# A change to a kernel

A Trainium2 kernel in Tile. Each change is traced through the code before it is run; then its result is given, and at the end why.

## The inputs

From the reference program:

~~~python
D_MODEL = 1024
BATCH = 1
SEQ = 256
DEPTH = 2
HEAD_DIM = 64
ROPE_THETA = 10000.0
A_Q_HEADS = 8
A_KV_HEADS = 2
A_WINDOW = 128
A_BLOCK = 128
B_Q_HEADS = 8
B_Q_RANK = 256
B_IDX_HEADS = 8
B_IDX_DIM = HEAD_DIM
B_TOPK_MAX = 256
B_QBLOCK = 128
C_HEADS = 16
C_BLOCK = 256
C_TOPK = 3
C_QCHUNK = 16
D_FF = 4 * D_MODEL
N_EVEN = (DEPTH + 1) // 2
N_ODD = DEPTH // 2
DN_ALPHA = (2 * DEPTH) ** 0.25
DN_BETA = (8 * DEPTH) ** -0.25
LN_EPS = 1e-5
RMS_EPS = 1e-6
AB_WIDTHS = (A_Q_HEADS * HEAD_DIM, A_KV_HEADS * HEAD_DIM, A_KV_HEADS * HEAD_DIM,
             B_Q_RANK, HEAD_DIM, HEAD_DIM, B_IDX_DIM, B_IDX_HEADS)
AB_IN_WIDTH = sum(AB_WIDTHS)
AB_MIX_WIDTH = (A_Q_HEADS + B_Q_HEADS) * HEAD_DIM
C_WIDTH = C_HEADS * HEAD_DIM
N_A_LAYERS = DEPTH // 2
N_B_LAYERS = DEPTH - N_A_LAYERS
HGRN_EXPAND = 128
HGRN_HEADS = D_MODEL // HGRN_EXPAND
HGRN_DK = HGRN_EXPAND
HGRN_DV = D_MODEL // HGRN_HEADS
HGRN_CHUNK = 64
MLA_HEADS = 16
MLA_NOPE = 128
MLA_ROPE = 64
MLA_V = 128
def setup_inputs(seed=0):
    out = dict(first_inputs(seed))
    for name, value in second_inputs(seed + 1).items():
        if name != "x":
            out[name + "_2"] = value
    return out
def setup_inputs(seed=0):
    import zlib
    import numpy as np
    out = dict(_drawn_inputs(seed))
    spreads = {}
    factors = {'ab_q_norm': 8.0,
     'ab_sinks': 6.295,
     'hgrn_norm_2': 3.351,
     'hgrn_g_norm_2': 4.693,
     'mla_norm_2': 8.0,
     'mla_q_norm_2': 8.0,
     'kv_in_norm_2': 8.0,
     'kv_norm_2': 8.0,
     'final_norm_2': 8.807,
     'mlp_norm_2': 4.258}
    for name, (base, spread) in spreads.items():
        noise = np.random.default_rng([zlib.crc32(name.encode()), seed]).standard_normal(out[name].shape)
        drawn = base * np.exp(spread * noise) if base else spread * noise
        out[name] = __import__('jax').numpy.asarray(drawn.astype(out[name].dtype))
    for name, factor in factors.items():
        out[name] = (out[name] * factor).astype(out[name].dtype)
    return out
~~~

## The kernel

This version passes the check below. Parts that the changes do not touch are left out, as marked.

~~~python
import math
from contextlib import ExitStack
import concourse.bass as bass
import concourse.tile as tile
from concourse import mybir
DT = mybir.dt
F32 = DT.float32
F32R = DT.float32r
BF16 = DT.bfloat16
U8 = DT.uint8
I32 = DT.int32
AF = mybir.ActivationFunctionType
ALU = mybir.AluOpType
AX = mybir.AxisListType
PSUM = bass.MemoryType.PSUM
D = 1024
KT = 8
ALPHA = 4.0 ** 0.25
LN_EPS = 1e-5
RMS_EPS = 1e-6
NEG = -1e30
FILL = -3e38
NTOP = 64
COLS = {}
# ... lines 25 to 36 stand in the diff
                  ("dup", 128)]:
    CST[_name] = (_n, _k)
    _n += _k
NCST = _n
NEARLY = CST["rope2"][0]
class Weights:
    def __init__(self, hi, lo, cuts):
        self.hi, self.lo, self.cuts = hi, lo, cuts
# ... lines 45 to 56 left out
        self.tiles, self.cut = tiles, cut
# ... lines 58 to 61 left out
class Stream:
    def __init__(self, kb, load_ahead):
        self.kb = kb
        self.items = []
        self.index = {}
# ... lines 67 to 71 left out
        self.raw = {}
        self.held, self.behind = (), ()
        self.extra = set()
    def hold(self, key, a, b, behind):
        i = self.index[key]
        self.held, self.behind = range(i + a, i + b), [x.ins if hasattr(x, "ins") else x for x in behind]
    def add(self, key, src, cols, cuts=None, gains=None, fn=None, step=512, f32=False, extra=False):
        self.index[key] = len(self.items)
        self.items.append((key, src, cols, gains, fn, step, cuts, f32))
        if extra:
            self.extra.add(key)
    def _load_to(self, i):
        kb = self.kb
        while self.nload <= min(i, len(self.items) - 1):
            key, src, cols = self.items[self.nload][:3]
# ... lines 87 to 93 left out
            raw = kb.pw.tile([128, 2048], F32, tag="raw", name=f"raw_{self.nload}", bufs=kb.RAW)
# ... lines 95 to 97 left out
    def _pieces(self, i):
        kb = self.kb
        nc = kb.nc
        key, src, cols, gains, fn, step, cuts, f32 = self.items[i]
        raw = self.raw.pop(i)
# ... lines 103 to 115 left out
        for a, b, g in gains:
            def pc(a=a, b=b, g=g):
                i, s = w.at(slice(a, b))
                if i == len(his):
                    pool, n = (kb.pw2, 2) if key in self.extra else (kb.pw, kb.HL)
                    his.append(pool.tile([128, kb.HW], F32R, tag="whi", name=kb.nm("whi"), bufs=n))
                    los.append(pool.tile([128, kb.HW], F32R, tag="wlo", name=kb.nm("wlo"), bufs=n))
                hi, lo = his[i][:, s], los[i][:, s]
                if g is None:
                    nc.scalar.activation(hi, raw[:, a:b], AF.Copy)
                    nc.vector.tensor_tensor(lo, raw[:, a:b], hi.bitcast(F32), op=ALU.subtract)
                else:
                    nc.scalar.activation(hi, raw[:, a:b], AF.Identity, scale=g)
                    nc.vector.scalar_tensor_tensor(lo, raw[:, a:b], g, hi.bitcast(F32),
                                                   op0=ALU.mult, op1=ALU.subtract)
# ... lines 131 to 151 left out
    def need(self, i):
        while self.nsplit <= i or (self.nsplit == i + 1 and self.queue):
            self.pump(1)
# ... lines 155 to 158 left out
class Kern:
    RAW = 4
    HW = 1024
# ... lines 162 to 170 left out
    def nm(self, s):
        self.uid += 1
        return f"{s}_{self.uid}"
    def ps(self, tag="scr", dtype=F32, shape=None):
        bufs = {"acc": 4, "scr": 2, "o": 2}[tag]
        return self.pp.tile([128, 512], dtype, tag=tag, name=self.nm(tag), bufs=bufs)
    def col(self, name, k=0, n=1):
        o, _ = COLS[name]
        return self.cols[:, o + k:o + k + n]
# ... lines 180 to 182 left out
        mm(ps, xh, wh, start=start, stop=False)
        mm(ps, xh, wl, start=False, stop=False)
        mm(ps, xl, wh, start=False, stop=stop)
# ... lines 186 to 193 left out
        mm(ps, wh, xh, start=start, stop=False)
        mm(ps, wh, xl, start=False, stop=False)
        mm(ps, wl, xh, start=False, stop=stop)
# ... lines 197 to 202 left out
    def small(self, n=1, tag=None, bufs=8):
        return self.psm.tile([128, n], F32, tag=tag or f"sm{n}", name=self.nm("sm"), bufs=bufs)
    def tm(self, name):
        return self.px.tile([128, 1024], F32, tag="tm", name=self.nm(name), bufs=8)
    def split_evac(self, hi, lo, ps, gain=None):
# ... lines 208 to 232 left out
            f = self.px.tile([128, 4, 128], F32, tag="w512", name=self.nm("aff"), bufs=4)
# ... lines 234 to 239 left out
    def setup(self):
        tc, nc, ctx, A = self.tc, self.nc, self.ctx, self.aps
        E = ctx.enter_context
        self.pc = E(tc.tile_pool(name="pc", bufs=1))
        self.pw = E(tc.tile_pool(name="pw", bufs=1))
        self.px = E(tc.tile_pool(name="px", bufs=1))
        self.psm = E(tc.tile_pool(name="psm", bufs=1))
        self.pp = E(tc.tile_pool(name="pp", bufs=1, space=PSUM))
        pc = self.pc
# ... lines 249 to 258 left out
        self.ident = c("ident")
# ... lines 260 to 263 left out
        self.sink = pc.tile([128, 8], F32, tag="sink", name="sink")
        self.mhalf = pc.tile([128, 8], F32, tag="mhalf", name="mhalf")
        nc.gpsimd.memset(self.mhalf, -0.5)
        self.ones = pc.tile([128, 128], F32, tag="ones", name="ones")
        nc.gpsimd.memset(self.ones, 1.0)
    def setup_late(self):
        nc, A, pc, c = self.nc, self.aps, self.pc, self.c
# ... lines 271 to 287 left out
    def rope1_tables(self):
        nc, pc = self.nc, self.pc
# ... lines 290 to 299 left out
        k = self.px.tile([128, 2, 32], F32, tag="rp", name="rk", bufs=6)
        nc.vector.tensor_scalar(k, ang, 1.0 / tp, MAGIC, op0=ALU.mult, op1=ALU.add)
        k2 = self.px.tile([128, 2, 32], F32, tag="rp", name="rk2", bufs=6)
        nc.vector.tensor_scalar(k2, k, -MAGIC, None, op0=ALU.add)
        r = ang
        for cc in (C1, C2, C3):
            r2 = self.px.tile([128, 2, 32], F32, tag="rp", name=self.nm("rr"), bufs=6)
# ... lines 307 to 309 left out
        rc = self.px.tile([128, 2, 2, 32], F32, tag="rpc", name="rc", bufs=1)
        nc.vector.tensor_scalar(rc[:, :, 1, :], r, PI, -PI, op0=ALU.min, op1=ALU.max)
        q = self.px.tile([128, 2, 32], F32, tag="rp", name="rq", bufs=6)
        nc.vector.tensor_scalar(q, r, math.pi / 2, None, op0=ALU.add)
        w = self.px.tile([128, 2, 32], F32, tag="rp", name="rw", bufs=6)
        nc.vector.tensor_scalar(w, q, math.pi, -tp, op0=ALU.is_gt, op1=ALU.mult)
        w2 = self.px.tile([128, 2, 32], F32, tag="rp", name="rw2", bufs=6)
        nc.vector.tensor_tensor(w2, q, w, op=ALU.add)
        nc.vector.tensor_scalar(rc[:, :, 0, :], w2, PI, -PI, op0=ALU.min, op1=ALU.max)
        sc = self.px.tile([128, 2, 2, 32], F32, tag="rpc2", name="sc", bufs=1)
        nc.scalar.activation(sc.rearrange("p a b c -> p (a b c)"), rc.rearrange("p a b c -> p (a b c)"), AF.Sin)
        tab = pc.tile([128, 2, 2, 2, 32], F32, tag="rtab", name="rtab")
# ... lines 322 to 328 left out
    def rope(self, out, src, nh, cos, sin):
        nc = self.nc
        a = self.px.tile([128, nh * 64], F32, tag="w512", name=self.nm("rpa"), bufs=4)
        b = self.px.tile([128, nh * 64], F32, tag="w512", name=self.nm("rpb"), bufs=4)
# ... lines 333 to 335 left out
        nc.vector.tensor_tensor(a3, s3, cos[:, None, :].to_broadcast([128, nh, 64]), op=ALU.mult)
        nc.vector.tensor_tensor(b3[:, :, 0:32], s3[:, :, 32:64],
                                sin[:, None, 0:32].to_broadcast([128, nh, 32]), op=ALU.mult)
        nc.vector.tensor_tensor(b3[:, :, 32:64], s3[:, :, 0:32],
                                sin[:, None, 32:64].to_broadcast([128, nh, 32]), op=ALU.mult)
        nc.vector.tensor_tensor(out, a, b, op=ALU.add)
    def ada_begin(self, i):
        acc = self.pc.tile([128, 24], F32, tag=f"adaacc{i}", name=f"adaacc{i}")
        mod = self.pc.tile([128, 24], F32, tag=f"adamod{i}", name=f"adamod{i}")
        return acc, mod
    def ada_piece(self, raw, j, acc, n):
        nc = self.nc
        def pc():
            junk = self.p1.tile([128, 1024], BF16, tag="junk", name=self.nm("junk"), bufs=1)
# ... lines 350 to 355 stand in the diff
        d = self.tm("diag").rearrange("p (a b) -> p a b", a=8)
        self.nc.gpsimd.tensor_tensor(d, self.ident[:, None, :].to_broadcast([128, 8, 128]),
                                     cols[:, :, None].to_broadcast([128, 8, 128]), op=ALU.mult)
        return d
    def bcast_diag(self, dst, d):
        nc = self.nc
        for g in range(2):
            p = self.ps("o")
            nc.tensor.matmul(p, self.ones, d[:, 4 * g:4 * g + 4, :].rearrange("p a b -> p (a b)"), start=True, stop=True)
            nc.scalar.activation(dst[:, g * 512:(g + 1) * 512], p, AF.Copy, scale=1.0 / ALPHA)
    def attn_scores(self, t, heads, qk, mask, scale, sink=None, norm_act=False):
        nc = self.nc
        nh = len(heads)
        nk = 512 // nh
        s = self.ps()
        nc.tensor.matmul(s, self.identb, mask, start=True, stop=False)
        ops = qk(heads, t, nk)
        for i, (j, n, q, k) in enumerate(ops):
            o = s[:, j * nk:(j + n) * nk]
            if n == 2:
                o = o.rearrange("p (a b) -> p a b", a=2)
            nc.tensor.matmul(o, q, k, start=False, stop=(i == len(ops) - 1))
        mx = self.small(nh, tag="mx")
        nc.vector.tensor_reduce(mx, s.rearrange("p (h k) -> p h k", h=nh), axis=AX.X, op=ALU.max)
        ng = self.small(nh, tag="ng")
        if sink is None:
            nc.vector.tensor_scalar(ng, mx, -scale, None, op0=ALU.mult)
        else:
            m = self.small(nh, tag="mxs")
            nc.vector.scalar_tensor_tensor(m, mx, scale, sink, op0=ALU.mult, op1=ALU.max)
            nc.vector.tensor_scalar(ng, m, -1.0, None, op0=ALU.mult)
        pt = self.pa.tile([128, 512], F32, tag="pt", name=self.nm("pt"), bufs=3)
        sm = self.small(nh, tag="sum")
        for j in range(nh):
            nc.scalar.activation(pt[:, j * nk:(j + 1) * nk], s[:, j * nk:(j + 1) * nk], AF.Exp,
                                 scale=scale, bias=ng[:, j:j + 1], accum_out=sm[:, j:j + 1])
        if sink is not None:
            e = self.small(nh, tag="es")
            nc.vector.tensor_tensor(e, sink, ng, op=ALU.add)
            es = self.small(nh, tag="es2")
            nc.scalar.activation(es, e, AF.Exp)
            sm2 = self.small(nh, tag="sum2")
            nc.vector.tensor_tensor(sm2, sm, es, op=ALU.add)
            sm = sm2
        rv = self.small(nh, tag="rv")
        nc.vector.reciprocal(rv, sm)
        for j in range(nh):
            sl = slice(j * nk, (j + 1) * nk)
            if norm_act:
                nc.scalar.activation(pt[:, sl], pt[:, sl], AF.Identity, scale=rv[:, j:j + 1])
            else:
                nc.vector.tensor_scalar(pt[:, sl], pt[:, sl], rv[:, j:j + 1], None, op0=ALU.mult)
        return pt
# ... lines 409 to 416 left out
    def attn_pv(self, t, heads, pT, v, o, split=True):
# ... lines 418 to 448 left out
            tmp = self.px.tile([128, 512], F32, tag="w512", name=self.nm("lnt"), bufs=4)
# ... lines 450 to 456 left out
        nm = self.small(1, tag="nm")
# ... lines 458 to 473 left out
                    nc.vector.tensor_tensor(gs, self.col("ln_g", 24, 8), self.col("hgrn_norm", 0, 8), op=ALU.mult)
                    nc.vector.tensor_tensor(gb, self.col("ln_b", 24, 8), self.col("hgrn_norm", 0, 8), op=ALU.mult)
# ... lines 476 to 508 left out
        nc.vector.tensor_tensor(s, self.col("ln_g", 8 * li, 8), mod[:, 8:16], op=ALU.mult)
        nc.vector.tensor_tensor(b, self.col("ln_b", 8 * li, 8), mod[:, 8:16], op=ALU.mult)
# ... lines 511 to 519 left out
    def mlp_items(self, name, extra=None):
        S, A = self.S, self.aps
# ... lines 522 to 528 left out
    def mlp(self, name, xT, hook=None, head=0):
        nc = self.nc
        xh, xl = xT
        acc = [[self.ps("acc") for _ in range(2)] for _ in range(2)]
# ... lines 533 to 543 left out
        if head:
# ... lines 545 to 552 left out
            for j in range(head):
                p = self.ps("o")
                for t in range(2):
# ... lines 556 to 559 left out
                    for ft in range(2):
                        nc.tensor.transpose(p[:, ft * 256 + t * 128:ft * 256 + t * 128 + 128],
                                            f[:, ft * 128:ft * 128 + 128], self.ident)
                hp[j] = p
        for j in range(16):
# ... lines 565 to 574 left out
            for ft in range(2):
                for kt in range(KT):
                    c = slice(kt * 256 + ft * 128, kt * 256 + ft * 128 + 128)
                    self.mmB(p[:, ft * 256:ft * 256 + 256], wt, c, xh[:, kt, :], xl[:, kt, :],
                             kt == 0, kt == KT - 1)
# ... lines 580 to 594 left out
        for j in (14, 15):
            wt = self.S.get((name, 2, j))
            for kt in range(2):
                parts.append((lambda t, j=j, kt=kt: tuple(a[:, kt * 256 + t * 128:kt * 256 + t * 128 + 128]
# ... lines 599 to 601 left out
    def mixer_ab(self, gate, early):
        nc, A, S = self.nc, self.aps, self.S
        acc0, mod0 = self.ada0
        for i in range(2):
            sl = slice(i * 512, i * 512 + 512)
            p = self.ps("o")
            nc.tensor.matmul(p, self.ones[0:1, :], self.crow[0:1, sl], start=True, stop=True)
# ... lines 609 to 614 stand in the diff
        cb = self.col("ada_b", 0, 96).rearrange("p (i w k) -> p i w k", i=4, w=3)
        nc.vector.tensor_copy(ab[:, :, 0, :], cb[:, :, 0, :])
        nc.vector.tensor_scalar(ab[:, :, 1:3, :].rearrange("p i w k -> p i (w k)"),
                                cb[:, :, 1:3, :].rearrange("p i w k -> p i (w k)"), 1.0, None, op0=ALU.add)
        m2 = mod0.rearrange("p (w k) -> p w k", w=3)
        a2 = acc0.rearrange("p (w k) -> p w k", w=3)
        b2 = self.adab[:, 0:24].rearrange("p (w k) -> p w k", w=3)
        xT = self.px.tile([128, KT, 256], F32, tag="xTh", name="hT", bufs=1)
        for kt in range(KT):
            if kt == 0:
                self.xtok = []
                for t in range(2):
                    x = self.tm("xt")
                    nc.sync.dma_start(x, A["x"][t * 128:(t + 1) * 128, :])
                    self.xtok.append(x)
                p0 = [self.ps("acc"), self.ps("acc")]
            if kt % 2 == 0:
                xp = self.ps("o")
                for k in range(2):
                    for t in range(2):
                        nc.tensor.transpose(xp[:, k * 256 + t * 128:k * 256 + t * 128 + 128],
                                            self.xtok[t][:, (kt + k) * 128:(kt + k) * 128 + 128], self.ident)
            S.need(S.index[("ada00", kt)])
            nc.vector.tensor_tensor(m2[:, 0:2, kt], a2[:, 0:2, kt], b2[:, 0:2, kt], op=ALU.add)
            nc.scalar.activation(xT[:, kt, :], xp[:, (kt % 2) * 256:(kt % 2) * 256 + 256], AF.Identity,
                                 scale=mod0[:, 8 + kt:9 + kt], bias=mod0[:, kt:kt + 1])
            if kt % 4 == 0:
                wt = S.get(("abin", 0, kt // 4))
            for t in range(2):
                k = kt % 4
                self.mm(p0[t][:, :456], (xT[:, kt, t * 128:t * 128 + 128],), wt, slice(k * 456, k * 456 + 456),
                        kt == 0, kt == KT - 1)
        cqT = self.pa.tile([128, 2, 256], F32, tag="cqT", name="cqT", bufs=1)
        kd, iw, bv, av, akd = [], [], [], [], []
        pT = self.ps("o")
        for t in range(2):
            p = p0[t]
            sq = self.px.tile([128, 256], F32, tag="sqj", name=self.nm("sqj"), bufs=2)
            ss = self.small(1, tag="ss")
            nc.scalar.activation(sq, p[:, 0:256], AF.Square, accum_out=ss)
            rs = self.small(1, tag="rs")
            self.rsqrt(rs, ss, 1.0 / 256, RMS_EPS)
            cn = self.pa.tile([128, 256], F32, tag="cn", name=self.nm("cn"), bufs=2)
            nc.vector.tensor_scalar(cn, p[:, 0:256], rs, None, op0=ALU.mult)
            for kt in range(2):
                nc.tensor.transpose(pT[:, kt * 256 + t * 128:kt * 256 + t * 128 + 128],
                                    cn[:, kt * 128:kt * 128 + 128], self.ident)
        for kt in range(2):
            nc.scalar.activation(cqT[:, kt, :], pT[:, kt * 256:kt * 256 + 256], AF.Identity,
                                 scale=self.col("ab_q_norm", kt))
# ... lines 665 to 668 left out
                p = self.ps(("acc", "scr")[nb])
# ... lines 670 to 720 left out
        self.sel_last = [None, None]
        def index_scores(t):
            nk = 128 * (t + 1)
            nh = 512 // nk
            sc = self.pa.tile([128, 256], F32, tag="isc", name=self.nm("isc"), bufs=2)
            for u in range(8 // nh):
# ... lines 727 to 731 left out
                rl = self.pa.tile([128, 512], F32, tag="pT", name=self.nm("rl"), bufs=2)
# ... lines 733 to 742 left out
        def select(t, sc):
# ... lines 744 to 746 left out
            for r in range(NTOP // 8):
                m8 = self.small(8, tag="m8")
                nc.vector.max(m8, w[:, :nk])
                if r < NTOP // 8 - 1:
                    w2 = self.pa.tile([128, 256], F32, tag="mr", name=self.nm("mr"), bufs=2)
# ... lines 752 to 754 left out
            gt = self.pa.tile([128, 256], F32, tag="sel", name=self.nm("gt"), bufs=4)
            cnt = self.small(1, tag="cnt")
            nc.vector.tensor_scalar(gt[:, :nk], sc[:, :nk], thr, 0.0, op0=ALU.is_gt, op1=ALU.add, accum_out=cnt)
            eq = self.pa.tile([128, 256], F32, tag="sel", name=self.nm("eq"), bufs=4)
            nc.vector.tensor_scalar(eq[:, :nk], sc[:, :nk], thr, None, op0=ALU.is_equal)
            cum = self.pa.tile([128, 256], F32, tag="sel", name=self.nm("cum"), bufs=4)
            nc.vector.tensor_tensor_scan(cum[:, :nk], eq[:, :nk], self.zero[:, :nk], 0.0, op0=ALU.add, op1=ALU.add)
            rem = self.small(1, tag="rem")
# ... lines 763 to 765 left out
            s4 = eq
            nc.vector.tensor_scalar(s4[:, :nk], gt[:, :nk], -1.0, -NEG, op0=ALU.add, op1=ALU.mult)
            nc.vector.tensor_tensor(s4[:, nk - 128:nk], s4[:, nk - 128:nk], self.c("lower"), op=ALU.add)
            mk = self.pa.tile([128, 512], BF16, tag="smask", name=self.nm("smask"), bufs=2)
            self.sel_last[t] = nc.vector.tensor_copy(mk.rearrange("p (h k) -> p h k", k=nk),
                                  s4[:, None, :nk].to_broadcast([128, 512 // nk, nk]))
            smask[t] = mk
        oT = {}
# ... lines 774 to 780 stand in the diff
                self.attn_pv(t, heads, pT, v,
                             lambda h: op[0][half(h), (h // 2) * 128:(h // 2) * 128 + 128])
                if heads[-1] == 7:
                    ts = slice(t * 128, t * 128 + 128)
                    p3 = op[0].rearrange("p (a b) -> p a b", a=4)
                    if base == 1:
                        if base not in oT:
                            oT[base] = [self.px.tile([128, 4, 256], F32R, tag="tm", name=self.nm("oT"), bufs=8)
                                        for _ in range(2)]
                        self.split_evac(oT[base][0][:, :, ts], oT[base][1][:, :, ts], p3)
                    else:
                        if base not in oT:
                            oT[base] = [self.px.tile([128, 4, 256], F32, tag="tm", name=self.nm("oT"), bufs=8)]
                        nc.scalar.activation(oT[base][0][:, :, ts], p3, AF.Copy)
                    done(t)
            return s1, s2
        def units(qT, kT, kidx, mask, v, base, done, sink=None):
            def qk(hs, t, nk):
# ... lines 799 to 801 left out
            for t in range(2):
                nh = 4 if t == 0 else 2
                op = [None]
                for u in range(8 // nh):
                    hs = list(range(u * nh, u * nh + nh))
                    us.append(unit(t, hs, qk, mask[t], 0.125, v, op, base, done,
                                   None if sink is None else self.sink[:, hs[0]:hs[0] + nh]))
            return us
        sc = [index_scores(t) for t in range(2)]
        pq = [self.ps("acc"), self.ps("acc")]
        for c in range(2):
            wt = S.get(("abin", 1, c))
            for t in range(2):
                for k in range(4):
                    x = slice(t * 128, t * 128 + 128)
                    q = 4 * c + k
                    self.mm(pq[t], (xT[:, q, x],), wt, slice(k * 512, k * 512 + 512),
# ... lines 819 to 828 stand in the diff
        def window():
            wt = S.get(("abin", 2, 0))
            pk = self.ps("acc")
            for t in range(2):
                for q in range(KT):
                    x = slice(t * 128, t * 128 + 128)
                    self.mm(pk[:, t * 256:t * 256 + 256], (xT[:, q, x],), wt,
                            slice(q * 256, q * 256 + 256), q == 0, q == KT - 1)
            for t in range(2):
                akd.append(rope_keys(t, pk[:, t * 256:t * 256 + 128], "akd"))
                v_ = self.pa.tile([128, 128], F32, tag="av", name=self.nm("av"), bufs=2)
                nc.scalar.activation(v_, pk[:, t * 256 + 128:t * 256 + 256], AF.Copy)
                av.append(v_)
            keysT(akd, kTa)
            ropeT(pq, aqT, "aq")
        def out_proj(base):
            parts = []
            for kt in range(4):
                if kt % 2 == 0:
                    wt = S.get(("about", 2 * base + kt // 2))
                parts.append((lambda t, kt=kt: tuple(o[:, kt, t * 128:t * 128 + 128] for o in oT[base]), wt, kt % 2))
# ... lines 850 to 855 left out
                            acc[tt][nb] = self.ps("acc")
                        c = slice(k * 1024 + nb * 512, k * 1024 + nb * 512 + 512)
                        self.mm(acc[tt][nb], lhs(tt), wt, c, i == 0, False)
        cm = lambda m: m.rearrange("p a b c -> p (a b c)")
        ua = units(aqT, kTa, lambda h: h // 4, [self.m_c0.rearrange("p a b -> p (a b)"), cm(self.m_w1)],
                   lambda h, b: av[b][:, (h // 4) * 64:(h // 4) * 64 + 64], 0, lambda t: None, sink=self.sink)
        ub = units(bqT, kTb, lambda h: 0, [lambda: smask[0], lambda: smask[1]],
                   lambda h, b: bv[b][:, 0:64], 1, lambda t: None)
# ... lines 864 to 872 stand in the diff
                out_proj(0)
                early(acc)
        self.attention(ub + ua, hook=hook)
        hook(12)
        return acc
    def mixer_c(self, xT, hook=None):
        nc, S = self.nc, self.S
# ... lines 880 to 882 left out
        for i in range(2):
            k = self.pa.tile([128, 2, 2, 256], F32, tag=f"ckT{i}", name=f"ckT{i}")
            nc.gpsimd.memset(k[0:64, :, 1, :], 0.0)
            nc.gpsimd.memset(k[64:128, :, 0, :], 0.0)
            ckT.append(k)
        def half(h):
            return slice(64 * (h % 2), 64 * (h % 2) + 64)
        def project(g):
            qkp = [self.ps("acc"), self.ps("acc")]
            vp = self.ps("acc")
            def qk(c, t, wt):
                for k in range(4):
# ... lines 895 to 897 left out
                    self.mmA(qkp[t], xh[:, kt, x], xl[:, kt, x], wt, w, kt == 0, kt == KT - 1)
            def val(t, wt):
                for kt in range(KT):
                    x = slice(t * 128, t * 128 + 128)
                    w = slice(kt * 256, kt * 256 + 256)
                    self.mmA(vp[:, t * 256:t * 256 + 256], xh[:, kt, x], xl[:, kt, x], wt, w,
                             kt == 0, kt == KT - 1)
            if g == 0:
                ws = [S.get(("cqk", g, c)) for c in range(2)]
                for c in range(2):
                    qk(c, 0, ws[c])
                wv = S.get(("cv", g))
                val(0, wv)
                for c in range(2):
                    qk(c, 1, ws[c])
                val(1, wv)
            else:
                for c in range(2):
                    wt = S.get(("cqk", g, c))
                    for t in range(2):
                        qk(c, t, wt)
# ... lines 919 to 921 left out
            v = self.pa.tile([128, 512], F32, tag="cvs", name=self.nm("cvs"), bufs=2)
# ... lines 923 to 938 left out
        def units(g, qT, kT, v):
            op = [None]
            def qk(hs, t, nk):
# ... lines 942 to 969 left out
        acc = [[self.ps("acc") for _ in range(2)] for _ in range(2)]
# ... lines 971 to 1006 left out
    def add_resid(self, acc, h, t, scale=None):
# ... lines 1008 to 1031 left out
        nc, S = self.nc, self.S
# ... lines 1033 to 1054 left out
            vp = [self.ps("acc"), self.ps("acc")]
# ... lines 1056 to 1080 left out
        acc = [[None, None], [None, None]]
# ... lines 1082 to 1189 left out
                            acc[t][nb] = self.ps("acc")
# ... lines 1191 to 1209 left out
        self.tail(acc, [(lambda t, k=k: tuple(a[:, k * 256 + t * 128:k * 256 + t * 128 + 128] for a in (yh, yl)), wt, k)
                        for k in range(2)], False)
        return acc
    def mixer_mla(self, xT, rstd):
        nc, S = self.nc, self.S
        xh, xl = xT
        pa = self.pa
        lat = [self.ps("acc"), self.ps("acc")]
# ... lines 1218 to 1226 left out
        kp = self.ps("acc")
        for kt in range(KT):
# ... lines 1229 to 1256 left out
                qp = self.ps("acc")
# ... lines 1258 to 1261 left out
                r = self.px.tile([128, 512], F32, tag="w512", name=self.nm("mqr"), bufs=4)
# ... lines 1263 to 1286 left out
                p = self.ps("acc")
# ... lines 1288 to 1301 left out
                    p = self.ps("acc")
# ... lines 1303 to 1311 left out
        def qk(hs, t, nk):
# ... lines 1313 to 1319 left out
        acc = [[None, None], [None, None]]
        scale = 192.0 ** -0.5
# ... lines 1322 to 1335 left out
                            acc[t][nb] = self.ps("acc")
                        c = slice(k * 1024 + nb * 512, k * 1024 + nb * 512 + 512)
                        self.mm(acc[t][nb], lhs(t), wt, c, g == 0 and i == 0, False)
        def mk(g, t, hs):
            def s1():
                m = (self.m_c0.rearrange("p a b -> p (a b)"), self.m_c1.rearrange("p a b c -> p (a b c)"))[t]
                return self.attn_scores(t, hs, qk, m, scale)
            def s2(pT):
                if hs[0] % 4 == 0:
                    state["o"] = self.ps("o")
                    mo = self.px.tile([128, 2, 512], F32R, tag="tm", name=self.nm("mo"), bufs=8)
# ... lines 1347 to 1366 left out
    def schedule_items(self):
        S, A = self.S, self.aps
        self.adas = [self.ada_begin(i) for i in range(4)]
        self.ada0 = self.adas[0]
        acc0, mod0 = self.ada0
        for kt in range(KT):
            def fn(raw, kt=kt):
                return [self.ada_piece(raw, 0, acc0, kt), self.ada_piece(raw, 1, acc0, 8 + kt)]
            S.add(("ada00", kt), A["ada"][kt], 2048, fn=fn)
            if kt % 4 == 0:
                S.add(("abin", 0, kt // 4), A["ab_in0"][kt // 4], 1824, f32=True)
        S.add("uq", A["ab_uq"], 2048, f32=True)
# ... lines 1379 to 1391 stand in the diff
                if j < 8:
                    ps = [self.ada_piece(raw, 0, acc, j), self.ada_piece(raw, 1, acc, 8 + j)]
                else:
                    ps = [self.ada_piece(raw, q, acc, 16 + 2 * (j - 8) + q) for q in range(2)]
                if j == 7:
                    ps.append(lambda: self.ada_bias(mod, acc, i, 0, 16))
                if j == 11:
                    ps.append(lambda: self.ada_bias(mod, acc, i, 16, 24))
                return ps
# ... lines 1401 to 1410 stand in the diff
            ex.setdefault(n + 1 if n < 4 else n - 2, []).append(lambda i=i, j=j: ada(i, j))
        self.mlp_items("m0", ex)
        for g in range(4):
            for c in range(2):
                S.add(("cqk", g, c), A["c_qk"][2 * g + c], 2048)
            S.add(("cv", g), A["c_v"][g], 2048)
            for j in (2 * g, 2 * g + 1):
                ada(3, j)
        for g in range(4):
            S.add(("cout", g), A["c_w_out"][g], 2048)
        ex = {j + 2: [lambda j=j: ada(3, 8 + j)] for j in range(4)}
        self.mlp_items("m1", ex)
        def hi(nb):
            for c in range(2):
                S.add(("hi", nb, c), A["h_i"][2 * nb + c], 2048)
        def hq(pr):
            S.add(("hqf", 2 * pr), A["h_qf"][2 * pr], 2048)
            S.add(("hqf", 2 * pr + 1), A["h_qf"][2 * pr + 1], 2048)
        def hg(pr):
            S.add(("hg", pr), A["h_g"][pr], 2048)
        def ho(pr):
            S.add(("ho", pr), A["h_o"][pr], 2048)
# ... lines 1433 to 1443 left out
        for c in range(2):
            g = []
            for k in range(4):
                kt = 4 * c + k
                g.append((k * 512, k * 512 + 256, self.col("kv_in_norm", kt)))
                g.append((k * 512 + 256, k * 512 + 512, self.col("mla_norm", kt)))
            S.add(("lat", c), A["lat"][c], 2048, gains=g)
        S.add("krope", A["krope"], 1024,
              gains=[(k * 128, k * 128 + 128, self.col("kv_in_norm", k)) for k in range(8)])
        S.add("uqr", A["uq_r"], 2048)
        for c in range(2):
            S.add(("uqn", c), A["uq_n"][c], 2048)
            S.add(("uk", c), A["uk"][c], 2048)
            S.add(("uv", c), A["uv"][c], 2048)
        for j in range(8):
            S.add(("mo", j), A["mla_o"][j], 2048)
        self.mlp_items("m3")
    def build(self):
        nc, tc = self.nc, self.tc
        self.setup()
        self.S = Stream(self, self.LA)
        self.schedule_items()
        S = self.S
        with ExitStack() as blk1:
            self.p1 = blk1.enter_context(tc.tile_pool(name="p1", bufs=1))
            self.csil = self.p1.tile([128, 1024], F32, tag="csil", name="csil")
            gate = self.p1.tile([128, 1024], F32, tag="gate", name="gate", bufs=1)
            with tc.tile_pool(name="pab", bufs=1) as self.pa:
# ... lines 1472 to 1478 left out
            for li in range(4):
# ... lines 1480 to 1492 left out
                gate = self.p1.tile([128, 1024], F32, tag="gate", name=self.nm("gate"), bufs=1)
# ... lines 1494 to 1500 left out
                if li == 1:
                    with tc.tile_pool(name="pcx", bufs=1) as self.pa:
                        acc = self.mixer_c(xT, gate_in)
                else:
# ... lines 1505 to 1511 left out
                    with tc.tile_pool(name="pml", bufs=1) as self.pm, tc.tile_pool(name="pw2", bufs=1) as self.pw2:
# ... lines 1513 to 1515 left out
        with tc.tile_pool(name="phg", bufs=1) as self.pa:
            acc = self.mixer_hgrn(xT, r1)
        h, xT, r1, r2 = self.resid_step(acc, h, None, (self.col("mlp_norm", 0, 8),))
        with tc.tile_pool(name="pml2", bufs=1) as self.pm, tc.tile_pool(name="pw3", bufs=1) as self.pw2:
            acc = self.mlp("m2", xT)
        h, xT, r1, r2 = self.resid_step(acc, h, r2, None)
        with tc.tile_pool(name="pmla", bufs=1) as self.pa:
            acc = self.mixer_mla(xT, r1)
        h, xT, r1, r2 = self.resid_step(acc, h, None, (self.col("mlp_norm", 8, 8),))
        with tc.tile_pool(name="pml3", bufs=1) as self.pm, tc.tile_pool(name="pw4", bufs=1) as self.pw2:
            fg = self.pm.tile([128, 1024], F32, tag="fg", name="fg")
            R = self.aps["rows"]
            nc.gpsimd.dma_start(fg, R[ROWS["final"]:ROWS["final"] + 1, :].to_broadcast([128, 1024]))
            acc = self.mlp("m3", xT)
            for t in range(2):
                self.fin(t)
                o = self.tm("h")
                ss = self.small(2, tag="ss2")
                for nb in range(2):
# ... lines 1535 to 1537 left out
                    j = self.px.tile([128, 512], F32, tag="w512", name=self.nm("lnt"), bufs=4)
                    nc.scalar.activation(j, o[:, sl], AF.Square, accum_out=ss[:, nb:nb + 1])
                s1 = self.small(1, tag="ss")
                nc.vector.tensor_tensor(s1, ss[:, 0:1], ss[:, 1:2], op=ALU.add)
                rs = self.small(1, tag="rs")
                self.rsqrt(rs, s1, 1.0 / D, RMS_EPS)
# ... lines 1544 to 1551 left out
def layout(inp):
# ... lines 1553 to 1555 left out
    def colv(v):
        return np.ascontiguousarray(v.reshape(-1, 128).T)
    def kchunk(w, per, n):
        K, N = w.shape
        return w.reshape(K // (128 * per), per, 128, N).transpose(0, 2, 1, 3).reshape(-1, 128, per * N)
    def nchunk(w, n):
        K, N = w.shape
        return w.reshape(K // 128, 128, N // n, n).transpose(2, 1, 0, 3).reshape(N // n, 128, K // 128 * n)
    def nkchunk(w, n, per):
        K, N = w.shape
        x = w.reshape(K // (128 * per), per, 128, N // n, n).transpose(3, 0, 2, 1, 4)
        return x.reshape(-1, 128, per * n)
    o = {}
    ada_b = a["ada_b"].reshape(4, 3072)
    cols = [np.concatenate([colv(ada_b[i]) for i in range(4)], 1),
            np.concatenate([colv(v) for v in a["ln_g"].reshape(4, D)], 1),
# ... lines 1572 to 1578 stand in the diff
    rows[1:5] = a["ln_g"].reshape(4, D)
# ... lines 1580 to 1585 stand in the diff
    o["pos"] = a["positions"][0].reshape(2, 128).T
    ada = []
# ... lines 1588 to 1597 stand in the diff
    aq, ak, av, cq, bk, bv, bik, biw = np.split(w, b[:-1], axis=1)
    o["ab_in0"] = kchunk(np.concatenate([cq, bk, bik, bv, biw], 1), 4, 456)
    o["ab_in1"] = kchunk(aq, 4, 512)
    o["ab_in2"] = kchunk(np.concatenate([ak, av], 1), 8, 256)[0]
    o["ab_uq"] = kchunk(np.concatenate([a["ab_w_uq"][0], a["ab_w_uiq"][0]], 1), 2, 1024)[0]
    o["ab_w_out"] = kchunk(a["ab_w_out"][0], 2, 1024)
    w = a["c_w_in"][0]
    qk = np.concatenate([np.concatenate([w[:, g * 256:g * 256 + 256], w[:, D + g * 256:D + g * 256 + 256]], 1)
                         for g in range(4)], 1)
    o["c_qk"] = nkchunk(qk, 512, 4)
    o["c_v"] = nchunk(w[:, 2 * D:], 256)
# ... lines 1609 to 1625 left out
    uq = a["mla_w_uq_2"][0].reshape(256, 16, 192)
    o["uq_r"] = kchunk(uq[:, :, 128:].reshape(256, 1024), 2, 1024)[0]
    o["uq_n"] = np.stack([kchunk(uq[:, 8 * c:8 * c + 8, :128].reshape(256, 1024), 2, 1024)[0] for c in range(2)])
# ... lines 1629 to 1636 left out
    put("ident", np.eye(128))
# ... lines 1638 to 1644 left out
    put("rope2", np.stack([cos, sin], 1).reshape(2, 128, 2, 64).transpose(1, 0, 2, 3).reshape(128, 256))
# ... lines 1646 to 1657 left out
def kernel(**inputs):
# ... lines 1659 to 1664 left out
    for name, arr in host.items():
        arrays[f"in_{name}_dram"] = arr
        aps[name] = nc.dram_tensor(f"in_{name}_dram", arr.shape, mybir.dt.from_np(arr.dtype), kind="ExternalInput").ap()
# ... lines 1668 to 1672 left out
~~~

## The check

Each version is built for the chip and then run in the instruction-level simulator with its race detector on. The run must end, and the outputs must be finite and agree with the reference within bounds. A version can fail by a data race, a semaphore race, a deadlock, NaN or inf, wrong values, a read of memory that it has not written, or a refusal by the build. The simulator fills memory that was never written with NaN and refuses most reads of bytes that still belong to an earlier tile. Tile gives a tile its slot at its first write; tiles of one tag take their slots in the order in which the code first writes them, while other ready work may be reordered; a deadlock over slots is found when the kernel is built.

## Change 1, to the kernel above

~~~diff
--- before.py
+++ after.py
@@ -25,12 +25,12 @@
 _n = 0
 for _name, _k in [("ada_b", 96), ("ln_g", 32), ("ln_b", 32), ("hgrn_norm", 8), ("lb0", 8), ("lb1", 8),
                   ("mlp_norm", 16), ("kv_in_norm", 8), ("mla_norm", 8), ("kv_norm", 2), ("mla_q_norm", 2),
-                  ("ab_q_norm", 2), ("g_norm", 1)]:
+                  ("ab_q_norm", 2), ("g_norm", 1), ("c", 8)]:
     COLS[_name] = (_n, _k)
     _n += _k
 NCOLS = _n
-ROWS = {"c": 0, "ln_g": 1, "ln_b": 5, "final": 9, "sinks": 10}
-NROWS = 11
+ROWS = {"c": 0, "ln_g": 1, "ln_b": 5, "final": 9, "sinks": 10, "gate_b": 11}
+NROWS = 12
 CST = {}
 _n = 0
 for _name, _k in [("ident", 128), ("inv", 32), ("lower", 128), ("upper", 128), ("rope2", 256), ("rope2T", 256),
@@ -350,6 +350,33 @@
             nc.vector.scalar_tensor_tensor(junk, raw[:, j * 1024:(j + 1) * 1024], 1.0, self.csil,
                                            op0=ALU.mult, op1=ALU.mult, accum_out=acc[:, n:n + 1])
         return pc
+    def ada_products(self, raw, ps, kt, o, n):
+        def pc():
+            for g in range(4):
+                self.nc.tensor.matmul(ps()[32 * g:32 * g + 32, 0:n], self.ccol[:, kt, :],
+                                      raw[:, o + g * n:o + g * n + n], start=kt == 0, stop=kt == KT - 1)
+        return pc
+    def ada_gate(self, ps, gate):
+        nc = self.nc
+        row = self.pa.tile([128, 256], F32, tag="grow", name="grow", bufs=1)
+        nc.vector.scalar_tensor_tensor(row, ps[:, 0:256], 1.0, self.gate_b, op0=ALU.add, op1=ALU.add)
+        for h in range(2):
+            p = self.ps("o")
+            for q in range(2):
+                g = 32 * (2 * h + q)
+                nc.tensor.matmul(p[:, q * 256:q * 256 + 256], self.ones[g:g + 1, :], row[g:g + 1, :],
+                                 start=True, stop=True)
+            nc.scalar.activation(gate[:, h * 512:h * 512 + 512], p, AF.Copy, scale=1.0 / ALPHA)
+    def ada_cols(self, ps, mod, i):
+        nc = self.nc
+        row = self.px.tile([128, 512], F32, tag="w512", name=self.nm("arow"), bufs=4)
+        nc.scalar.activation(row, ps, AF.Copy)
+        p = self.ps("o")
+        for j in range(4):
+            nc.tensor.transpose(p[:, j * 128:j * 128 + 128], row[:, j * 128:j * 128 + 128], self.ident)
+        v = lambda a: a.rearrange("p (g j) -> p j g", g=4)
+        nc.vector.tensor_tensor(v(mod[:, 0:16]), p.rearrange("p (j g r) -> p j g r", j=4, g=4)[:, :, :, 0],
+                                v(self.adab[:, 24 * i:24 * i + 16]), op=ALU.add)
     def ada_bias(self, mod, acc, i, a, b):
         self.nc.vector.tensor_tensor(mod[:, a:b], acc[:, a:b], self.adab[:, 24 * i + a:24 * i + b], op=ALU.add)
     def diag(self, cols):
@@ -609,6 +636,15 @@
             e = self.px.tile([128, 512], F32, tag="w512", name=self.nm("ce"), bufs=4)
             nc.scalar.activation(e, p, AF.Sigmoid)
             nc.vector.tensor_tensor(self.csil[:, sl], p, e, op=ALU.mult)
+        e = self.small(8, tag="csg")
+        nc.scalar.activation(e, self.col("c", 0, 8), AF.Sigmoid)
+        self.ccol = self.pa.tile([128, KT, 32], F32, tag="ccol", name="ccol")
+        nc.gpsimd.tensor_tensor(self.ccol, self.col("c", 0, 8)[:, :, None].to_broadcast([128, KT, 32]),
+                                e[:, :, None].to_broadcast([128, KT, 32]), op=ALU.mult)
+        self.gate_b = self.pa.tile([128, 256], F32, tag="gate_b", name="gate_b")
+        for g in range(4):
+            nc.sync.dma_start(self.gate_b[32 * g:32 * g + 32, :],
+                              A["rows"][ROWS["gate_b"]:ROWS["gate_b"] + 1, 256 * g:256 * g + 256].to_broadcast([32, 256]))
         self.setup_late()
         self.adab = self.pc.tile([128, 96], F32, tag="adab", name="adab")
         ab = self.adab.rearrange("p (i w k) -> p i w k", i=4, w=3)
@@ -774,7 +810,7 @@
         def unit(t, heads, qk, mask, scale, v, op, base, done, sink=None):
             def s1():
                 m = mask() if callable(mask) else mask
-                return self.attn_scores(t, heads, qk, m, scale, sink, True)
+                return self.attn_scores(t, heads, qk, m, scale, sink)
             def s2(pT):
                 if heads[0] == 0:
                     op[0] = self.ps("o")
@@ -819,10 +855,11 @@
                              q == 0, q == KT - 1)
         qTs = self.px.tile([128, KT, 256], F32, tag="xTl", name="qTs", bufs=1)
         bqT = ropeT(bqp, qTs[:, 4:8, :], "bq")
+        S.need(S.index["ada00g", 3])
         self.cst_late()
         for t in range(2):
             select(t, sc[t])
-        S.hold(("ada00g", 0), 0, 16, [self.sel_last[1]])
+        S.hold(("about", 2), 0, 4, [self.sel_last[1]])
         acc = [[None, None], [None, None]]
         kTa = self.px.tile([128, 2, 2, 256], F32, tag="tm", name="kTa", bufs=8)
         aqT = qTs[:, 0:4, :]
@@ -864,9 +901,12 @@
         def hook(i):
             if i == 0:
                 window()
+                S.need(S.index["ada", 1, 7])
+            if i == 3:
+                self.ada_gate(self.astrip["gate0"], gate)
+            if i == 7:
+                self.ada_cols(self.astrip["ada1"], self.adas[1][1], 1)
             if i == 11:
-                S.need(S.index["ada00g", 3])
-                self.bcast_diag(gate, self.diag(mod0[:, 16:24]))
                 self.load_gb(0)
             if i == 12:
                 out_proj(1)
@@ -1379,13 +1419,21 @@
         for c in range(2):
             S.add(("abin", 1, c), A["ab_in1"][c], 2048, f32=True)
         S.add(("abin", 2, 0), A["ab_in2"], 2048, f32=True)
+        def strips(key):
+            def ps():
+                if key not in self.astrip:
+                    self.astrip[key] = self.ps("acc")
+                return self.astrip[key]
+            return ps
+        self.astrip = {}
         def gate0(j):
             def fn(raw):
-                ps = [self.ada_piece(raw, q, acc0, 16 + 2 * j + q) for q in range(2)]
-                if j == 3:
-                    ps.append(lambda: self.ada_bias(mod0, acc0, 0, 16, 24))
-                return ps
+                return [self.ada_products(raw, strips("gate0"), 2 * j + q, 1024 * q, 256) for q in range(2)]
             S.add(("ada00g", j), A["ada"][8 + j], 2048, fn=fn)
+        def ada1(kt):
+            def fn(raw):
+                return [self.ada_products(raw, strips("ada1"), kt, 0, 512)]
+            S.add(("ada", 1, kt), A["ada"][12 + kt], 2048, fn=fn)
         def ada(i, j):
             acc, mod = self.adas[i]
             def fn(raw):
@@ -1401,10 +1449,10 @@
             S.add(("ada", i, j), A["ada"][12 * i + j], 2048, fn=fn)
         for j in range(4):
             gate0(j)
+        for kt in range(KT):
+            ada1(kt)
         for j in range(4):
             S.add(("about", (j + 2) % 4), A["ab_w_out"][(j + 2) % 4], 2048, f32=j >= 2)
-            ada(1, 2 * j)
-            ada(1, 2 * j + 1)
         ex = {}
         order = [(1, j) for j in range(8, 12)] + [(2, j) for j in range(12)]
         for n, (i, j) in enumerate(order):
@@ -1572,7 +1620,7 @@
             np.concatenate([colv(v) for v in a["ln_b"].reshape(4, D)], 1),
             colv(a["hgrn_norm_2"][0]), colv(a["hgrn_lb_logits_2"][0]), colv(a["hgrn_lb_logits_2"][1]),
             colv(a["mlp_norm_2"].reshape(-1)), colv(a["kv_in_norm_2"]), colv(a["mla_norm_2"][0]),
-            colv(a["kv_norm_2"]), colv(a["mla_q_norm_2"][0]), colv(a["ab_q_norm"][0]), colv(a["hgrn_g_norm_2"][0])]
+            colv(a["kv_norm_2"]), colv(a["mla_q_norm_2"][0]), colv(a["ab_q_norm"][0]), colv(a["hgrn_g_norm_2"][0]), colv(a["c"][0])]
     o["cols"] = np.concatenate(cols, 1)
     rows = np.zeros((NROWS, D), f32)
     rows[0] = a["c"][0]
@@ -1580,6 +1628,7 @@
     rows[5:9] = a["ln_b"].reshape(4, D)
     rows[9] = a["final_norm_2"]
     rows[10, :8] = a["ab_sinks"][0]
+    rows[11] = ada_b[0, 2 * D:]
     o["rows"] = rows
     x = a["x"][0]
     o["x"] = x
@@ -1588,10 +1637,13 @@
     for l in range(2):
         for s in range(2):
             w = a["ada_w"][l, s].T.reshape(3, KT, 128, D)
+            k = a["ada_w"][l, s].reshape(KT, 128, 3 * D)
             for kt in range(KT):
-                ada.append(w[0:2, kt].transpose(1, 0, 2).reshape(128, 2 * D))
+                ada.append(k[kt, :, 0:2 * D] if (l, s) == (0, 1) else
+                           w[0:2, kt].transpose(1, 0, 2).reshape(128, 2 * D))
             for j in range(4):
-                ada.append(w[2, 2 * j:2 * j + 2].transpose(1, 0, 2).reshape(128, 2 * D))
+                ada.append(k[2 * j:2 * j + 2, :, 2 * D:].transpose(1, 0, 2).reshape(128, 2 * D) if (l, s) == (0, 0)
+                           else w[2, 2 * j:2 * j + 2].transpose(1, 0, 2).reshape(128, 2 * D))
     o["ada"] = np.stack(ada)
     w = a["ab_w_in"][0]
     b = np.cumsum([512, 128, 128, 256, 64, 64, 64, 8])
~~~

### Trace

1. Hunks in order.
- `COLS` gains `c` (8 columns), `ROWS` gains `gate_b` at row 11.
- New `ada_products` (matmuls into four 32-partition strips of one `acc` bank), `ada_gate` (tag `grow`, two `o` tiles, one-row matmuls), `ada_cols` (`w512`, one `o` tile, transposes, add into `mod`).
- `mixer_ab`: new `csg`, `ccol` [128,8,32], `gate_b` [128,256] with four DMAs.
- `unit`: normalisation moves from ScalarE to VectorE.
- `S.need` of `("ada00g", 3)` moves before `cst_late`; the hold moves to the `about` items.
- `hook`: need of `("ada",1,7)` at 0, `ada_gate` at 3, `ada_cols` at 7; `bcast_diag` removed at 11.
- `strips` takes `acc` tiles lazily; `gate0` and the new `ada1` use `ada_products`.
- Item order: all `ada1(kt)` come before `about`.
- Host: column `c`, row 11, and the untransposed layout for gate (0,0) and shift/scale (0,1).

2. Host and setup writes. `colv(a["c"][0])` is [128,8], last in both lists. `ccol[p,kt,r]` is c times sigmoid(c) at element 128kt+p, all SBUF, legal for GpSimd. The four DMAs cover partitions 0-31 up to 96-127 of `gate_b`, each with columns 256g onward of row 11. Both tiles are written whole before any read.

3. `ada_products` for `gate0`. `raw` of item j holds k[2j] in columns 0:1024 and k[2j+1] in 1024:2048. For j=0, q=0: kt=0, o=0, strips read 0:256 up to 768:1024. For j=3, q=1: kt=7, o=1024, the last strip reads 1792:2048, inside `raw`. For `ada1`, n=512 and strip 3 reads 1536:2048. Outputs are [32,256] or [32,512] float32, at most one bank, starting at partitions 0/32/64/96.

Does `start` on strip g clear another strip's sum? The Trainium skill, "PSUM — Partial Sum Buffer", states that the first matmul clears bits only in the quadrants it writes, and that groups in different quadrants of one bank are independent. Each strip is its own quadrant and starts at kt=0; these are column tiles, which may share a bank.

4. Slots of `acc` (4). Before `pq`, `bqp` is used by `ropeT(bqp, ...)`; its allocation is left out (line 669 offers `acc` or `scr`). `pq` takes two slots and lives until `ropeT(pq, aqT, "aq")` in `window`. The `gate0` strip is first written no later than the new need and lives until hook 3. `pk` is the fourth tile. `S.get(("abin", 2, 0))` in `window` needs nothing beyond `need`'s rule `nsplit == i + 1`. The `ada1` strip is forced after `window()`, when `pk` and `pq` have their last readers traced. Could `pump` write `ada1` before `pk`? That would ask for five `acc` tiles on four slots and might close a cycle, but the bodies of `pump` and `attention` are left out. On the printed lines hook 0 traces `pk` first. The out-projection tiles come at hook 12 or later, after both strips are released at hooks 3 and 7.

5. `ada_gate`, the VectorE line. `row = (ps[:, 0:256] + 1.0) + gate_b`: one PSUM input, one SBUF input, both from partition 0. All 128 partitions of columns 0:256 were written in step 3. The 1.0 matches the `+1` that `ab[:, :, 1:3, :]` gave the gate before. Row 32g holds gate elements 256g to 256g+255.

6. `ada_gate`, the matmuls. `g = 32 * (2 * h + q)`. For h=0: q=0 uses `ones[0:1]`, `row[0:1]`, writes `p[:, 0:256]`; q=1 uses `ones[32:33]`, `row[32:33]`, writes `p[:, 256:512]`. For h=1 the rows are 64 and 96, into a second `o` tile. The values are right: `gate[:, 512h + 256q ...]` gets elements 256(2h+q), scaled by 1/ALPHA as in `bcast_diag`. The second `start=True` clears bits only; both groups are single matmuls, so the data of columns 0:256 stays.

Do the two matmuls of one h collide? The Trainium skill, "TensorE: Matmul & The Clock Gate", states that the row position of a tile follows the start partition of `lhsT` and `rhs`, and that matmuls in distinct row groups run concurrently, starting a few ns apart. With K=1 at partitions 0 and 32 these are row tiles 0 and 32. `p = self.ps("o")` is [128,512] float32, 2 KiB per partition, one bank. Both outputs have M=128 and cover all four quadrants of that bank.

The Trainium skill, "PSUM — Partial Sum Buffer", states that different row tiles cannot access one bank at the same time, that software must synchronise them, and that such writes into one bank and quadrant raise a collision at four or more columns. Here each writes 256 columns. What stands between them? The loop over q holds only the matmul. The column ranges are disjoint, so no data dependency joins them, and Tile gives two TensorE instructions queue order only, which is not enough across row tiles. Both operands come from the same `row` write, so the second has no later wait. The pair is unordered on the bank, for h=0 and again for h=1 with rows 64 and 96.

7. `ada_cols`. `row` copies all [128,512] of the `ada1` strip, fully written. Transpose j puts `row[32g+r, 128j+c]` at `p[c, 128j+32g+r]`, which is output element 512g+128j+c, column 4g+j of `mod`. `v` maps `(g j)` to the same index, r=0 is taken, and `adab[:, 24:40]` is the bias of i=1. The four transposes use all 128 rows, one row tile. `mod[:, 0:16]` of layer 1 was formerly written by `ada_bias` at j=7 of `ada(1, ·)`, now removed; hook 7 replaces it, and `ada(1, 8..11)` still fills 16:24.

8. Slots of `o` (2). Attention holds `op[0]` for one t at a time. `ada_gate` takes two tiles in turn; the second waits for the first's `activation` or for `op[0]`. Allocation among released slots depends on the pipeline in `attention`, which is left out. The first tile's reader depends on nothing later, so a slot frees without a cycle. `ada_cols` needs one tile.

9. Remaining hunks. The VectorE normalisation computes the same product in place on `pt`, with `rv` as pointer scalar from partition 0. The hold now covers the four `about` items behind `sel_last[1]`; their consumers run at hook 12, after `select`. The removed block leaves `mod0[:, 16:24]` unwritten; its printed reader `diag(mod0[:, 16:24])` goes with it. SBUF in `pab` grows by 3 KiB per partition; the total cannot be formed.

10. Weighing. Values, shapes and first writes hold on the printed lines. A slot cycle on `acc` or lack of space rests on unseen code and is only possible. The row-tile pair in step 6 writes one bank with nothing ordering it, on every schedule, first at hook 3. The forecast is a PSUM bank conflict reported as a data race; a refusal of the same pair at build time is the next most likely.

Verdict before the run: it fails with a data race (chance of passing: 24 in 100).

### Result

The version failed with a data race.

~~~text
PsumBankConflict: PSUM bank conflict (core 0): PE WRITE(o_196_850) and the earlier PE WRITE(o_196_850) both use PSUM bank 1, partitions 0-31, and nothing orders them: the earlier instruction is PE instruction #197 and engine PE is only synchronized with PE instructions through #185. PSUM collision: two Tensor Engine matmuls from different row tiles (stationary operands at SBUF partitions 0 and 32, tiling mode 32x128) write the same PSUM bank quadrant (partitions 0-127 and 0-127) without ordering. The PE array runs different row tiles of one tiling mode concurrently; on trn2 this is NRT error 1004 (PSUM_COLLISION) at 4 or more fp32 columns per matmul and silently wrong sums at 1-2 columns.
Prior Instruction I-851 :  PE Matmult out=[dt.float32@o_196_850_set:[[512, 128], [1, 256]]] in=[dt.float32@grow_848_set:[[256, 1], [1, 256]], dt.float32@ones_82_set:[[128, 1], [1, 128]]] start_tensor_calc=True stop_tensor_calc=True tile_size=(32, 128) tile_position=(0, 0) 
Current Instruction I-852 :  PE Matmult out=[dt.float32@o_196_850_set+256:[[512, 128], [1, 256]]] in=[dt.float32@grow_848_set+8192:[[256, 1], [1, 256]], dt.float32@ones_82_set+4096:[[128, 1], [1, 128]]] start_tensor_calc=True stop_tensor_calc=True tile_size=(32, 128) tile_position=(32, 0)  update:S[PE_49]+=6
~~~

## Trying a fix

Step 6 found this. Both writes to `o_196_850`, I-851 and I-852, are `ada_gate` matmuls for `h=0`: `grow` rows 0 and 32, tile positions (0, 0) and (32, 0), bank 1, halves 0 and +256. Rows 64 and 96 repeat it for `h=1`. Each row tile needs its own PSUM tile.

~~~diff
--- before.py
+++ after.py
@@ -361,11 +361,9 @@
         row = self.pa.tile([128, 256], F32, tag="grow", name="grow", bufs=1)
         nc.vector.scalar_tensor_tensor(row, ps[:, 0:256], 1.0, self.gate_b, op0=ALU.add, op1=ALU.add)
-        for h in range(2):
+        for g in range(4):
             p = self.ps("o")
-            for q in range(2):
-                g = 32 * (2 * h + q)
-                nc.tensor.matmul(p[:, q * 256:q * 256 + 256], self.ones[g:g + 1, :], row[g:g + 1, :],
-                                 start=True, stop=True)
-            nc.scalar.activation(gate[:, h * 512:h * 512 + 512], p, AF.Copy, scale=1.0 / ALPHA)
+            nc.tensor.matmul(p[:, 0:256], self.ones[32 * g:32 * g + 1, :], row[32 * g:32 * g + 1, :],
+                             start=True, stop=True)
+            nc.scalar.activation(gate[:, g * 256:g * 256 + 256], p[:, 0:256], AF.Copy, scale=1.0 / ALPHA)
     def ada_cols(self, ps, mod, i):
         nc = self.nc
~~~

Each `o` tile now receives one matmul, so two live row tiles never share a bank. A reused slot is written only after the `activation` that read the earlier matmul, which orders the two. The four quarters of `gate` keep their values. The loop takes four `o` tiles in turn instead of two, but each reader waits on nothing later, so one free slot suffices. A hidden fault at hook 7 or beyond is the main remaining risk. Chance of passing: 84 in 100.

The patched version passed the check.

The run confirms that giving each row tile its own `o` tile clears the conflict for all four rows of `grow`, and that no later fault appears in the simulator; the patched version was not run on a chip. The patch cures the fault. It gives up the one-bank pairing: four tiles and four `activation` calls replace two of each, and a matmul may wait for a slot.

## Why change 1 failed

The deciding rule comes from the Trainium skill, "PSUM — Partial Sum Buffer": different row tiles must not access one bank at the same time, and software must order them. Before the change, `bcast_diag` used all 128 rows and one matmul per bank, so it had one row tile.

A chip would be harmed too: the same page reports error 1004 at four or more fp32 columns, and each matmul writes 256.

The trace in hindsight. Step 6 decided it, and it holds. Step 4 has one order wrong: it puts the use of `bqp` before `pq`, but in the code `bqT = ropeT(bqp, ...)` stands after the matmuls into `pq`, so `bqp` is still live while `pq` is written. The build shows that no slot cycle came of it.

Step 4 rested on left-out lines (`bqp`'s allocation, `pump`), step 8 on the left-out `attention`, and step 9 left the SBUF total open. The failing version built and ran, which settles the slot-cycle and space doubts and the build refusal named in step 10. The patched version keeps what steps 3, 5, 7 and 9 describe, and its pass agrees with them, though no run tested those hunks alone. Step 8 counts two `o` tiles for `ada_gate`; the patched version takes four in turn, and it built as well. The failing run did not reach the h=1 pair at rows 64 and 96; the patch separates it in the same way.

To carry over. When a change adds matmuls with a short contraction dimension, compute each operand's start partition and check whether two different row tiles write the same PSUM bank and quadrant with no wait between them. Disjoint columns and queue order do not order such a pair when both matmuls are in one tiling mode.
